# A change to a kernel

A Trainium2 kernel in raw Bass. Each change is traced through the code before it is run; then its result is given, and at the end why.

## The inputs

From the reference program:

~~~python
D_MODEL = 1024
BATCH = 1
SEQ = 256
DEPTH = 2
HEAD_DIM = 64
ROPE_DIM = HEAD_DIM // 4
ROPE_THETA = 500000.0
Q_BLOCK = 128
FOX_HEADS = D_MODEL // (2 * HEAD_DIM)
NSA_HEADS = D_MODEL // (2 * HEAD_DIM)
NSA_KV_GROUPS = 2
NSA_HPG = NSA_HEADS // NSA_KV_GROUPS
CMP_BLOCK = 32
CMP_STRIDE = 16
CMP_HIDDEN = 2 * HEAD_DIM
SLC_BLOCK = 64
SLC_TOPK = 16
WINDOW = 512
DIFF_HEADS = D_MODEL // (2 * HEAD_DIM)
MEM_TOKENS = 256
MEM_HEADS = 4
D_FF = 256 * math.ceil(8 * D_MODEL / 3 / 256)
N_EVEN = (DEPTH + 1) // 2
N_ODD = DEPTH // 2
RMS_EPS = 1e-6
FOX_W = FOX_HEADS * HEAD_DIM
NSA_W = NSA_HEADS * HEAD_DIM
NSA_KV_W = NSA_KV_GROUPS * HEAD_DIM
EVEN_SPLITS = (FOX_W, FOX_W, FOX_W, FOX_HEADS, NSA_W) + (NSA_KV_W,) * 6 + (3 * NSA_HEADS,)
EVEN_IN = sum(EVEN_SPLITS)
MIX_W = FOX_W + NSA_W
DIFF_QK_W = DIFF_HEADS * 2 * HEAD_DIM
DIFF_V_W = DIFF_HEADS * 2 * HEAD_DIM
ODD_IN = 2 * DIFF_QK_W + DIFF_V_W
MEM_W = MEM_HEADS * HEAD_DIM
GRID_W = 64
EPS = 1e-6
NA_HEADS = 8
def setup_inputs(seed=0):
    out = dict(first_inputs(seed))
    for name, value in second_inputs(seed + 1).items():
        if name != "x":
            out[name + "_2"] = value
    return out
def setup_inputs(seed=0):
    import zlib
    import numpy as np
    out = dict(_drawn_inputs(seed))
    spreads = {}
    factors = {'ev_cmp_pos_k': 8.0,
     'ev_cmp_pos_v': 3.152,
     'od_subln_g': 4.622,
     'ffn1_norm_2': 4.678,
     'na_q_norm_2': 8.0,
     'na_k_norm_2': 8.0,
     'na_rpb_2': 26.411,
     'gla_gf_bias_2': 55.808,
     'gla_gb_bias_2': 57.512,
     'gla_out_norm_2': 7.679,
     'mla_cq_norm_2': 8.0,
     'mla_ckv_norm_2': 6.295,
     'mla_q_norm_2': 8.0,
     'mla_k_norm_2': 8.0,
     'ffn2_norm_2': 4.799,
     'gla_gf_up_2': 8.0,
     'gla_gb_up_2': 8.0}
    for name, (base, spread) in spreads.items():
        noise = np.random.default_rng([zlib.crc32(name.encode()), seed]).standard_normal(out[name].shape)
        drawn = base * np.exp(spread * noise) if base else spread * noise
        out[name] = __import__('jax').numpy.asarray(drawn.astype(out[name].dtype))
    for name, factor in factors.items():
        out[name] = (out[name] * factor).astype(out[name].dtype)
    return out
~~~

## The kernel

This version passes the check below. Parts that the changes do not touch are left out, as marked.

~~~python
import itertools
import math
from collections import namedtuple
from contextlib import ExitStack
import numpy as np
import concourse.bass as bass
from concourse import mybir
F32 = mybir.dt.float32
F32R = mybir.dt.float32r
BF16 = mybir.dt.bfloat16
I32 = mybir.dt.int32
ALU = mybir.AluOpType
ACT = mybir.ActivationFunctionType
AX = mybir.AxisListType
P = 128
T = 256
TT = T // P
# ... lines 18 to 28 left out
NC = (T - CMP_BLOCK) // CMP_STRIDE + 1
# ... lines 30 to 34 left out
EV, at = {}, 0
# ... lines 36 to 43 left out
GRID_W = 64
# ... lines 45 to 53 left out
ZC, at = {}, 0
# ... lines 55 to 97 left out
    same = (p[:, None] // GLA_CHUNK) == (p[None, :] // GLA_CHUNK)
# ... lines 99 to 116 left out
        arrays.append(np.concatenate(cols, axis=1))
    return (*arrays, where)
def small_arrays(inputs):
    tiles, at_, row_of = [[], []], [0, 0], {}
# ... lines 121 to 153 left out
    def up(self, k=1):
        self.n += k
        return self.sem, k
    def now(self):
        return self.sem, self.n
# ... lines 159 to 164 left out
        self.held = False
        self.drained = start
# ... lines 167 to 174 left out
        self.groups, self.n = groups, n
# ... lines 176 to 192 left out
        self.at = self.asked = 0
# ... lines 194 to 263 left out
def program(nc, a, const_where, col_of, out):
    ctx = ExitStack()
    with ctx:
# ... lines 267 to 307 left out
        probs = sb("probs", [P, 2, 2, TT * T], over=("tmp", 0))
# ... lines 309 to 315 left out
        up = sb("up", [GLA_RANK + 1, 2, T])
# ... lines 317 to 323 left out
        bf_ident = sb("bf_ident", [P, P], BF16)
# ... lines 325 to 330 left out
        act_did = signal("act_did")
        dve_did = signal("dve_did")
        pool_did = signal("pool_did")
# ... lines 334 to 347 left out
        banks = [Bank(ctx.enter_context(nc.psum_tensor(f"bank{i}", [P, 512], F32)), dve_did.now()) for i in range(8)]
# ... lines 349 to 351 left out
        block = ctx.enter_context(nc.Block())
# ... lines 353 to 381 left out
            def _(sp):
                if i >= RAW_SLOTS:
                    sp.wait_ge(*units[i - RAW_SLOTS].used)
                for dst, src in u.parts(u.raw):
                    sp.dma_start(dst, src).then_inc(*slot_landed[slot].up(16))
            u.landed = slot_landed[slot].now()
            u.asked = turn["steps"]
        def part(i, pieces=1):
# ... lines 390 to 396 left out
                def _(dve):
                    dve.wait_ge(*rounded)
                    dve.tensor_tensor(lo_[:, cs], raw_[:, cs], hi[:, cs].bitcast(F32), ALU.subtract).then_inc(
                        *dve_did.up())
# ... lines 401 to 484 left out
        def to_T_steps(groups, nblk, src, dst, width=P, scale=None, group=2, dst_lo=None, ready=None, after=None,
                       times=None, on=None):
# ... lines 487 to 566 left out
        def unit_steps(h, k0, u, nk, c, n, pair, there, evac, at=None):
# ... lines 568 to 570 left out
        def tile_steps(tt, h, k0, u, nk, c, n, pair, there, evac, at=None):
# ... lines 572 to 575 left out
            for ka in range(0, kk, step):
                last = ka + step == kk
                @block.tensor
                def _(pe):
                    if there is not None and (ka == 0 or there(k0 + ka + step) is not there(k0 + ka)):
                        turned = there(k0 + ka + step)
                        pe.wait_ge(*turned.act)
                        pe.wait_ge(*turned.dve)
# ... lines 584 to 687 left out
        def power(dst, n, scale, squared=None, eps=EPS):
            @block.vector
            def _(dve):
                if squared is not None:
                    dve.wait_ge(*squared)
                dve.wait_ge(*dve_did.now())
                dve.tensor_scalar(dst, dst, scale, eps, ALU.mult, ALU.add).then_inc(*dve_did.up())
            @block.gpsimd
            def _(pool):
                pool.wait_ge(*dve_did.now())
                pool.tensor_tensor(dst, dst, C("minus_half")[:, 0:n], ALU.pow).then_inc(*pool_did.up())
        def rstd_rows(src, dst):
            start = marks()
            @block.scalar
            def _(act):
# ... lines 703 to 706 left out
                for tt in range(TT):
                    act.activation(sq[:, tt, :], src[:, tt, :], ACT.Square,
                                   accum_out=dst[:, tt:tt + 1]).then_inc(*act_did.up())
            power(dst, TT, 1.0 / D, act_did.now())
        def rstd_heads(*each):
# ... lines 712 to 724 left out
            for (src, dst, heads, w, squares), (v, done) in zip(each, squared):
                @block.vector
                def _(dve):
# ... lines 728 to 731 left out
                    for tt in range(TT):
                        dve.tensor_reduce(dst[:, tt * heads:(tt + 1) * heads], v[:, tt], AX.X,
                                          ALU.add).then_inc(*dve_did.up())
                power(dst, TT * heads, 1.0 / w)
        def scale_heads(dst, src, r, heads):
            w = src.shape[3]
            def part(eng, tt):
# ... lines 739 to 743 left out
            def _(dve):
                dve.wait_ge(*before.pe)
                dve.wait_ge(*before.act)
                dve.wait_ge(*before.dve)
                dve.wait_ge(*before.pool)
                part(dve, 0).then_inc(*dve_did.up())
            @block.gpsimd
            def _(pool):
# ... lines 752 to 754 left out
                pool.wait_ge(*before.pool)
                part(pool, 1).then_inc(*pool_did.up())
        attended = {}
        def flat(v):
            return v.rearrange("p (j w) -> p j w", j=2)
        def attention(groups, pT, after=None, plan=None):
            before = after or marks()
            st = [dict() for _ in groups]
            def view(i, j):
                return st[i]["banks"][j].t[:, :].rearrange("p (t k) -> p t k", t=TT)
            def tile(i, j, tt):
                n = groups[i]["n"]
                at = (T - n[0], T)[tt] if n[0] == P else tt * T
                return st[i]["banks"][j].t[:, at:at + n[tt]]
            def diagonal(i, j):
                return view(i, j)[:, :, P:T]
            def scores(i):
                g, s = groups[i], st[i]
                s["banks"] = [next_bank() for _ in range(2)]
                for bank in s["banks"]:
                    bank.held = True
                @block.tensor
                def _(pe):
                    for bank in s["banks"]:
                        pe.wait_ge(*bank.drained)
                    if i == 0:
                        pe.wait_ge(*before.act)
                        pe.wait_ge(*before.dve)
                        pe.wait_ge(*before.pool)
                    if g.get("keys"):
                        keys = g["keys"]()
                        pe.wait_ge(*keys.act)
                        pe.wait_ge(*keys.dve)
                    masked = g.get("mask") is not None
                    for tt in range(TT):
                        pairs = [g["qk"](j, tt) for j in range(2)]
                        for m in range(len(pairs[0])):
                            for j in range(2):
                                l, r = pairs[j][m]
                                mm = pe.matmul(tile(i, j, tt), l, r, start=(m == 0 and (tt == 0 or not masked)),
                                               stop=(m == len(pairs[j]) - 1 and not masked), skip_group_check=True)
                    if g.get("decay"):
                        for j in range(2):
                            l, r = g["decay"](j)
                            pe.matmul(st[i]["banks"][j].t[:, P:2 * T], l, r, start=False, stop=False, skip_group_check=True)
                    if masked:
                        for j in range(2):
                            w = g["mask"].shape[2]
                            mm = pe.matmul(diagonal(i, j) if w == P else view(i, j)[:, :, 0:w], bf_ident[:, :], g["mask"],
                                           start=False, stop=True, skip_group_check=True)
                    mm.then_inc(*pe_did.up())
                s["scored"] = pe_did.now()
            def maxed(i):
                g, s = groups[i], st[i]
                js = jobstat[:, i % 2, :]
                nmax = max(g["n"])
                s["maxed"] = []
                for j in range(2):
                    @block.vector
                    def _(dve):
                        dve.wait_ge(*s["scored"])
                        if i == 0 and j == 0:
                            dve.wait_ge(*before.pe)
                            dve.wait_ge(*before.act)
                            dve.wait_ge(*before.dve)
                            dve.wait_ge(*before.pool)
                        if g.get("bias"):
                            bias, there = g["bias"](j)
                            dve.wait_ge(*there)
                            if i > 1:
                                dve.wait_ge(*st[i - 2]["turned"][j])
                            dve.scalar_tensor_tensor(probs[:, i % 2, j, :].rearrange("p (t k) -> p t k", t=TT), view(i, j),
                                                     g["scale"], bias, ALU.mult, ALU.add).then_inc(*dve_did.up())
                            dve.wait_ge(*dve_did.now())
                            dve.tensor_reduce(js[:, 4 + 2 * j:6 + 2 * j],
                                              probs[:, i % 2, j, :].rearrange("p (t k) -> p t k", t=TT), AX.X, ALU.max,
                                              negate=True).then_inc(*dve_did.up())
                        else:
                            plain = g["scale"] == 1.0 and not g.get("guard")
                            peak = js[:, 4 + 2 * j:6 + 2 * j] if plain else js[:, 2 * j:2 * j + 2]
                            if g["n"][0] == g["n"][1]:
                                dve.tensor_reduce(peak, view(i, j)[:, :, 0:nmax], AX.X, ALU.max,
                                                  negate=True).then_inc(*dve_did.up())
                            else:
                                for tt in range(TT):
                                    dve.tensor_reduce(peak[:, tt:tt + 1], tile(i, j, tt), AX.X, ALU.max,
                                                      negate=True).then_inc(*dve_did.up())
                            if not plain:
                                dve.wait_ge(*dve_did.now())
                                if g.get("by_row"):
                                    dve.tensor_tensor(js[:, 4 + 2 * j:6 + 2 * j], peak, g["by_row"](j),
                                                      ALU.mult).then_inc(*dve_did.up())
                                else:
                                    dve.tensor_scalar(js[:, 4 + 2 * j:6 + 2 * j], peak, g["scale"], -NEG / 100, ALU.mult,
                                                      ALU.min).then_inc(*dve_did.up())
                    s["maxed"].append(dve_did.now())
            def exped(i):
                g, s = groups[i], st[i]
                js = jobstat[:, i % 2, :]
                s["exped"] = []
                for j in range(2):
                    @block.scalar
                    def _(act):
                        act.wait_ge(*s["maxed"][j])
                        if i == 0 and j == 0:
                            act.wait_ge(*before.pe)
                            act.wait_ge(*before.act)
                            act.wait_ge(*before.dve)
                            act.wait_ge(*before.pool)
                        if i > 1:
                            act.wait_ge(*st[i - 2]["turned"][j])
                        for tt in range(TT):
                            n = g["n"][tt]
                            p = probs[:, i % 2, j, tt * T:tt * T + n]
                            act.activation(p, p if g.get("bias") else tile(i, j, tt), ACT.Exp,
                                           bias=js[:, 4 + 2 * j + tt:5 + 2 * j + tt],
                                           scale=(1.0 if g.get("bias") else g["by_row"](j)[:, tt:tt + 1]
                                                  if g.get("by_row") else g["scale"]),
                                           accum_out=js[:, 8 + 2 * j + tt:9 + 2 * j + tt]).then_inc(*act_did.up())
                    s["exped"].append(act_did.now())
                    s["banks"][j].drained = s["maxed"][j] if g.get("bias") else s["exped"][j]
                    s["banks"][j].held = False
            def normed(i):
                g, s = groups[i], st[i]
                js = jobstat[:, i % 2, :]
                s["normed"] = []
                sums, recip = js[:, 8:12], js[:, 12:16]
                @block.vector
                def _(dve):
                    dve.wait_ge(*s["exped"][1])
# ... lines 885 to 889 left out
                    if g.get("mul"):
                        at, by = g["mul"]
                        r = js[:, 12 + at:16]
# ... lines 893 to 896 left out
                for j in range(2):
                    @block.vector
                    def _(dve):
                        r = js[:, 12 + 2 * j:14 + 2 * j]
                        for tt in range(TT):
                            p = probs[:, i % 2, j, tt * T:tt * T + g["n"][tt]]
                            dve.tensor_scalar(p, p, r[:, tt:tt + 1], None, ALU.mult).then_inc(*dve_did.up())
                    s["normed"].append(dve_did.now())
            def turned(i):
                g, s = groups[i], st[i]
                kw = g["kw"]
                s["turned"], s["tbanks"] = [], []
                for j in range(2):
                    bank = next_bank()
                    @block.tensor
                    def _(pe):
                        pe.wait_ge(*bank.drained)
                        pe.wait_ge(*s["normed"][j])
                        for n, (kb, tt) in enumerate(g["slots"]):
                            m = pe.transpose(bank.t[0:kw, n * P:(n + 1) * P],
                                             probs[:, i % 2, j, tt * T + kb * P:tt * T + kb * P + kw], ident)
                        m.then_inc(*pe_did.up())
                    s["turned"].append(pe_did.now())
                    s["tbanks"].append(bank)
            def copied(i):
                g, s = groups[i], st[i]
                kw, w = g["kw"], len(g["slots"]) * P
                @block.scalar
                def _(act):
                    act.wait_ge(*s["turned"][0])
                    act.copy(pT[0:kw, 0, 0:w], s["tbanks"][0].t[0:kw, 0:w]).then_inc(*act_did.up())
                s["tbanks"][0].drained = act_did.now()
                @block.vector
                def _(dve):
                    dve.wait_ge(*s["turned"][1])
                    dve.tensor_copy(pT[0:kw, 1, 0:w], s["tbanks"][1].t[0:kw, 0:w]).then_inc(*dve_did.up())
                s["tbanks"][1].drained = dve_did.now()
            def summed(i):
                g, s = groups[i], st[i]
                kw = g["kw"]
                first = g.get("first", True)
                bank = s["sum"] = next_bank() if first else st[i - 1]["sum"]
                bank.held = True
                by_key = [[(n, tt) for n, (b, tt) in enumerate(g["slots"]) if b == kb] for kb in range(g["keys_n"])]
                @block.tensor
                def _(pe):
# ... lines 943 to 950 left out
                    if g["by"] == "rows":
                        for tt in range(TT):
                            terms = [(j, n, b) for n, (b, t2) in enumerate(g["slots"]) if t2 == tt for j in range(2)]
                            for e, (j, n, b) in enumerate(terms):
                                m = pe.matmul(bank.t[:, tt * P:(tt + 1) * P], pT[0:kw, j, n * P:(n + 1) * P], g["v"](j, b),
                                              start=(e == 0), stop=(e == len(terms) - 1), skip_group_check=True)
# ... lines 957 to 976 left out
                    def _(act):
                        act.wait_ge(*full)
                        act.copy(g["out"], bank.t[:, 0:TT * P].rearrange("p (t w) -> p t w", t=TT)).then_inc(*act_did.up())
# ... lines 980 to 984 left out
                def _(act):
                    act.wait_ge(*full)
                    act.copy(hi, bank.t[:, 0:w]).then_inc(*act_did.up())
                @block.vector
                def _(dve):
                    dve.wait_ge(*act_did.now())
                    dve.tensor_tensor(lo, bank.t[:, 0:w], hi.bitcast(F32), ALU.subtract).then_inc(*dve_did.up())
# ... lines 992 to 1028 left out
        def ffn(ready, r, finish, following=None):
# ... lines 1030 to 1034 left out
            hid_done, turned, split, down_done = {}, {}, {}, {}
# ... lines 1036 to 1054 left out
            def hidden(c, tiles=range(TT)):
                full = pe_did.now()
                for tt in tiles:
# ... lines 1058 to 1069 left out
                    def _(dve):
                        dve.wait_ge(*act_did.now())
                        dve.wait_ge(*turn["normed"][tt])
                        if c >= 2:
                            dve.wait_ge(*turned[c - 2])
# ... lines 1075 to 1077 left out
            def transposes(c):
# ... lines 1079 to 1090 left out
                def _(act):
                    act.wait_ge(*turned[c])
                    if c >= 2:
                        act.wait_ge(*down_done[c - 2])
                    act.copy(ff_hi[:, c % 2, :, :], ps).then_inc(*act_did.up())
                @block.vector
                def _(dve):
                    dve.wait_ge(*act_did.now())
                    dve.tensor_tensor(ff_lo[:, c % 2, :, :], ps, ff_hi[:, c % 2, :, :].bitcast(F32),
                                      ALU.subtract).then_inc(*dve_did.up())
# ... lines 1101 to 1184 left out
        def add_half(tt, c, n, bank, full):
            @block.vector
            def _(dve):
                dve.wait_ge(*full)
                dve.wait_ge(*squares_read["x"])
                xs = x[:, tt, c:c + n]
                dve.scalar_tensor_tensor(xs, bank.t[:, :], 0.5, xs, ALU.mult, ALU.add).then_inc(*dve_did.up())
# ... lines 1192 to 1194 left out
        def begin_norm(src, col, r):
            start = marks()
            HALF = KD // 2
# ... lines 1198 to 1232 left out
            def rstd_tile(tt):
                @block.scalar
                def _(act):
                    act.wait_ge(*start.pool)
                    act.wait_ge(*x_ready[tt][1])
                    act.activation(sq[:, tt, :], src[:, tt, :], ACT.Square,
                                   accum_out=r[:, tt:tt + 1]).then_inc(*act_did.up())
# ... lines 1240 to 1279 left out
            def _(sp):
                sp.wait_ge(*gain_used[g])
                sp.dma_start(gain[:, g, :], src.partition_broadcast(P)).then_inc(*gain_landed[g].up(16))
# ... lines 1283 to 1285 left out
        class Sublayer:
# ... lines 1287 to 1289 left out
            def leave(self, tt, c, n, bank, full, between=None, half=None):
                src = bank.t[:, 0:n]
                if half is not None:
                    kept, there = half
                    @block.vector
                    def _(dve):
                        dve.wait_ge(*full)
                        dve.wait_ge(*there)
                        dve.tensor_tensor(o_buf[:, tt, c:c + n], src, kept[:, c:c + n], ALU.add).then_inc(*dve_did.up())
# ... lines 1299 to 1302 left out
                def _(act):
# ... lines 1304 to 1306 left out
                    act.activation(sq[:, tt, c:c + n], src, ACT.Square, scale=D ** -0.5,
                                   accum_out=stat[:, 56 + half * 2 + tt:57 + half * 2 + tt]).then_inc(*act_did.up())
# ... lines 1309 to 1329 left out
                def _(dve):
                    dve.wait_ge(*self.squared)
                    dve.scalar_tensor_tensor(stat[:, 60 + tt:61 + tt], stat[:, 56 + tt:57 + tt], EPS,
                                             stat[:, 58 + tt:59 + tt], ALU.add, ALU.add).then_inc(*dve_did.up())
                @block.gpsimd
                def _(pool):
                    pool.wait_ge(*dve_did.now())
                    pool.tensor_tensor(stat[:, 60 + tt:61 + tt], stat[:, 60 + tt:61 + tt], C("minus_half")[:, 0:1],
                                       ALU.pow).then_inc(*pool_did.up())
# ... lines 1339 to 1342 left out
                def _(dve):
                    dve.wait_ge(*squared)
                    dve.wait_ge(*landed)
                    dve.tensor_tensor(o_buf[:, tt, c:c + 512], src, gv[:, c:c + 512], ALU.mult).then_inc(*dve_did.up())
# ... lines 1347 to 1375 left out
        def _(sp):
            sp.dma_start(x[:, 0, :], a["x"][0, 0:P, :]).then_inc(*const_landed.up(16))
# ... lines 1378 to 1380 left out
        def _(sp):
            sp.dma_start(x[:, 1, :], a["x"][0, P:T, :]).then_inc(*second_landed.up(16))
# ... lines 1383 to 1385 left out
        def _(sp):
            sp.dma_start(const[:, FIRST:CONST_N], a["const"][:, FIRST:CONST_N]).then_inc(*more_landed.up(16))
        load_first(2)
        @block.sync
        def _(sp):
            sp.dma_start(early[:, :], a["early"]).then_inc(*late_landed.up(16))
            for at_, m in ((0, "k"), (HD, "k"), (2 * HD, "v")):
                sp.dma_start(w2_kv[:, at_:at_ + HD], a[f"ev_cmp_w2_{m}"][0]).then_inc(*late_landed.up(16))
            sp.dma_start(gate[:, :, :], a["mem"][0].rearrange("(t p) d -> p t d", p=P)).then_inc(*late_landed.up(16))
# ... lines 1395 to 1406 left out
        def _(dve):
            dve.wait_ge(*landed)
        @block.gpsimd
        def _(pool):
            pool.memset(rs[:, :], 1.0).then_inc(*pool_did.up())
        @block.scalar
        def _(act):
            act.wait_ge(*pool_did.now())
            act.activation(small[:, 0:1], rs[:, 31:32], ACT.Copy, scale=1.0).then_inc(*act_did.up())
            act.wait_ge(*landed)
        @block.gpsimd
        def _(pool):
            pool.wait_ge(*landed)
        bank = next_bank()
        @block.tensor
        def _(pe):
            pe.wait_ge(*landed)
            for tile in range(2):
                m = pe.transpose(bank.t[:, tile * P:(tile + 1) * P], rows[:, tile, :], ident)
            m.then_inc(*pe_did.up())
# ... lines 1427 to 1436 left out
        bank.drained = dve_did.now()
        @block.scalar
        def _(act):
            act.wait_ge(*bank.drained)
# ... lines 1441 to 1487 left out
        def _(dve):
            dve.tensor_copy(bf_ident[:, :], ident).then_inc(*dve_did.up())
# ... lines 1490 to 1500 left out
            def _(dve):
                dve.wait_ge(*more_landed.now())
                dve.tensor_copy(bf_causal[:, :], causal[:, 0:P]).then_inc(*dve_did.up())
                dve.tensor_copy(bf_short[:, 0:TT * NC], C("cmp")).then_inc(*dve_did.up())
                dve.tensor_copy(bf_window[:, :], C("na")).then_inc(*dve_did.up())
# ... lines 1506 to 1579 left out
                def _(act):
                    act.wait_ge(*full)
                    act.wait_ge(*mem_marks["normed"])
                    act.activation(memory_kv[l][:, tt, :], bank.t[:, 0:n], ACT.Copy, scale=r).then_inc(*act_did.up())
# ... lines 1584 to 1605 left out
        def half_of_o(k0, after, scale=None):
# ... lines 1607 to 1611 left out
        def even_mixer(post_gain):
# ... lines 1613 to 1629 left out
                def _(dve):
                    dve.wait_ge(*logged)
                    for m in range(3):
                        dve.tensor_copy(lf3[:, :, 32 * m:32 * m + FOX_H], lfs).then_inc(*dve_did.up())
# ... lines 1634 to 1689 left out
                def _(act):
                    act.wait_ge(*before.pe)
                    act.wait_ge(*before.act)
                    act.wait_ge(*before.dve)
                    act.activation(sgate, z[:, :, EV["gl"]:EV["gl"] + 3 * NSA_H], ACT.Sigmoid).then_inc(*act_did.up())
# ... lines 1695 to 1716 left out
            def compress():
# ... lines 1718 to 1745 left out
                        def _(dve):
                            dve.wait_ge(*pe_did.now())
                            dve.tensor_copy(wins[m][:, g, :], bank.t[:, 0:T]).then_inc(*dve_did.up())
# ... lines 1749 to 1769 left out
                    def _(dve):
                        dve.wait_ge(*before.pool)
                        dve.wait_ge(*pe_did.now())
                        dve.tensor_copy(pos_h, bank.t[:, 2 * NC:2 * NC + 1]).then_inc(*dve_did.up())
# ... lines 1774 to 1780 left out
                    def _(act):
                        act.wait_ge(*positioned)
                        act.activation(hidden, bank.t[:, 0:2 * NC], ACT.Gelu_apprx_tanh,
                                       bias=sq[:, 0, 64 + m:65 + m]).then_inc(*act_did.up())
# ... lines 1785 to 1788 left out
                for m, (hidden, active) in enumerate(inner):
                    bank = next_bank()
                    @block.tensor
                    def _(pe):
# ... lines 1793 to 1797 left out
                        else:
                            for g in range(2):
                                mm = pe.matmul(bank.t[0:NC, g * HD:(g + 1) * HD], hidden[:, g * NC:(g + 1) * NC],
# ... lines 1801 to 1815 left out
                def _(act):
                    act.wait_ge(*full)
                    act.copy(half_out[tt][:, c:c + n], bank.t[:, 0:n]).then_inc(*act_did.up())
                bank.drained = there[f"half {tt} {c}"] = act_did.now()
            def side():
                HALF = KD // 2
# ... lines 1822 to 1850 left out
                last = memory_multiply(1, HALF, 0)
# ... lines 1852 to 1937 left out
        def diff_mixer(post_gain):
# ... lines 1939 to 1992 left out
            def norm_steps(half):
# ... lines 1994 to 1998 left out
                def _(act):
                    act.wait_ge(*before.act)
                    act.wait_ge(*before.dve)
                    for tt in range(TT):
                        act.activation(v[:, tt], o[:, tt], ACT.Square).then_inc(*act_did.up())
# ... lines 2004 to 2006 left out
                def _(dve):
                    dve.wait_ge(*squared)
                    for tt in range(TT):
                        dve.tensor_reduce(r[:, tt * HH:(tt + 1) * HH], v[:, tt], AX.X, ALU.add).then_inc(*dve_did.up())
# ... lines 2011 to 2051 left out
        def memory_attention(l, products, post_gain):
# ... lines 2053 to 2055 left out
            queried, turned_q, scored, peaked, exped, scaled, copied, summed = ({} for _ in range(8))
# ... lines 2057 to 2072 left out
                def _(dve):
                    dve.wait_ge(*full)
                    dve.wait_ge(*turn["normed"][tt])
                    dve.tensor_scalar(z[:, tt, 0:W], bank.t[:, 0:W], rs[:, tt:tt + 1], None,
                                      ALU.mult).then_inc(*dve_did.up())
# ... lines 2078 to 2090 left out
                    def _(dve):
                        dve.wait_ge(*pe_did.now())
                        dve.tensor_scalar(qT[:, 0:PAIRS, ts_], ps, HD ** -0.5, None, ALU.mult).then_inc(*dve_did.up())
# ... lines 2094 to 2096 left out
                    def _(act):
                        act.wait_ge(*pe_did.now())
                        act.activation(qT[:, 0:PAIRS, ts_], ps, ACT.Copy, scale=HD ** -0.5).then_inc(*act_did.up())
# ... lines 2100 to 2118 left out
            def peak(tt, j):
                @block.vector
                def _(dve):
                    dve.wait_ge(*scored[tt])
                    dve.tensor_reduce(jobstat[:, tt, 2 * j:2 * j + 2],
                                      banks_of[tt, j].t[:, :].rearrange("p (h k) -> p h k", h=PAIRS), AX.X, ALU.max,
                                      negate=True).then_inc(*dve_did.up())
                peaked[tt, j] = dve_did.now()
            def powers(tt, j):
                bank = banks_of[tt, j]
                @block.scalar
                def _(act):
                    act.wait_ge(*peaked[tt, j])
                    for hp in range(PAIRS):
                        h = 2 * j + hp
                        act.activation(p_of(tt, j, hp), bank.t[:, hp * T:(hp + 1) * T], ACT.Exp,
                                       bias=jobstat[:, tt, h:h + 1], scale=1.0,
                                       accum_out=jobstat[:, tt, 4 + h:5 + h]).then_inc(*act_did.up())
                exped[tt, j] = bank.drained = act_did.now()
                bank.held = False
            def normalise(tt, j):
                @block.vector
                def _(dve):
                    dve.wait_ge(*exped[tt, j])
# ... lines 2143 to 2164 left out
                    def _(act):
                        act.wait_ge(*full)
                        act.copy(pT_of(tt, j), bank.t[:, :]).then_inc(*act_did.up())
# ... lines 2168 to 2170 left out
                def _(dve):
                    dve.wait_ge(*full)
                    dve.tensor_copy(pT_of(tt, j), bank.t[:, :]).then_inc(*dve_did.up())
                copied[tt, j] = bank.drained = dve_did.now()
            def values(tt):
                bank, ts_ = next_bank(), slice(tt * P, (tt + 1) * P)
                @block.tensor
                def _(pe):
# ... lines 2179 to 2181 left out
                    for hp in range(PAIRS):
                        for kb in range(2):
                            for j in range(2):
                                at, n = W + (2 * hp + j) * HD, 2 * hp + kb
                                m = pe.matmul(bank.t[j * HD:(j + 1) * HD, hp * P:(hp + 1) * P], kv[:, kb, at:at + HD],
                                              pT_of(tt, j)[:, n * P:(n + 1) * P], start=(kb == 0), stop=(kb == 1),
                                              skip_group_check=True)
# ... lines 2189 to 2191 left out
                def _(act):
                    act.wait_ge(*pe_did.now())
                    act.copy(h_hi[:, 0:PAIRS, ts_], ps).then_inc(*act_did.up())
                @block.vector
                def _(dve):
                    dve.wait_ge(*act_did.now())
                    dve.tensor_tensor(h_lo[:, 0:PAIRS, ts_], ps, h_hi[:, 0:PAIRS, ts_].bitcast(F32),
                                      ALU.subtract).then_inc(*dve_did.up())
# ... lines 2200 to 2262 left out
            for bank in banks[4:8]:
                bank.held = True
# ... lines 2265 to 2294 left out
        def load_bias(l, h):
# ... lines 2296 to 2298 left out
            def _(sp):
# ... lines 2300 to 2303 left out
                for qr in range(rows_n):
                    tt, part = qr // 2, (qr % 2) * GRID_W
# ... lines 2306 to 2309 left out
                    sp.dma_start(bias_h[s][part:part + GRID_W, tt, :].rearrange("p (r c) -> p r c", r=rows_n),
# ... lines 2311 to 2314 left out
            def _(act):
                act.wait_ge(*after.pe)
                act.wait_ge(*after.act)
                act.wait_ge(*after.dve)
                act.activation(dst, src, ACT.Silu).then_inc(*act_did.up())
        gate_there, gate_used, mixed, last = {}, {}, {}, {}
        def start_gates(before, chunks=chunked(D)):
            def gates(tt, c, n, bank, full):
                @block.scalar
                def _(act):
                    act.wait_ge(*full)
                    act.wait_ge(*gate_used.get((tt, c), before.dve))
                    act.activation(gate[:, tt, c:c + n], bank.t[:, 0:n], ACT.Sigmoid,
                                   scale=rs[:, tt:tt + 1]).then_inc(*act_did.up())
                bank.drained = gate_there[(tt, c)] = act_did.now()
            fillers.append(gemm_steps(h_in, KD, chunks, gates, before))
        def start_branch(i, ready):
            before = marks()
            def mix(tt, c, n, bank, full):
                mine, sum_ = gate[:, tt, c:c + n], o_buf[:, tt, c:c + n]
                @block.vector
                def _(dve):
                    dve.wait_ge(*full)
                    dve.wait_ge(*gate_there[(tt, c)])
                    dve.wait_ge(*before.dve)
                    dve.tensor_tensor(sum_ if i == 0 else mine, bank.t[:, 0:n], mine, ALU.mult).then_inc(*dve_did.up())
                bank.drained = dve_did.now()
                if i == 0:
                    gate_used[(tt, c)] = mixed[(tt, c)] = dve_did.now()
                    return
                @block.gpsimd
                def _(pool):
                    pool.wait_ge(*dve_did.now())
                    pool.wait_ge(*mixed[(tt, c)])
                    pool.tensor_tensor(sum_, sum_, mine, ALU.add).then_inc(*pool_did.up())
                gate_used[(tt, c)] = mixed[(tt, c)] = pool_did.now()
                if i == 2:
                    last[tt, c] = pool_did.now()
            fillers.append(gemm_steps(y_in, 4, chunked(D), mix, ready, isinstance(ready, Ready)))
        def project(l, ready):
            turn["pieces"] = 2
            to_z = to_sbuf(lambda tt, c, n: z[:, tt, c:c + n], rs_of(0))
            q, k = heads_of(ZC["naq"], NA_H), heads_of(ZC["nak"], NA_H)
            rq, rk = rs[:, 2:2 + TT * NA_H], stat[:, 16:16 + TT * NA_H]
            normed = []
            def evac(tt, c, n, bank, full):
                to_z(tt, c, n, bank, full)
                if tt < TT - 1:
# ... lines 2363 to 2382 left out
            turned = Marks(pe_did.now(), act_did.now(), dve_did.now(), normed[0].pool)
            fill(4)
            return turned, normed
        def neighborhood(l, after, projected):
# ... lines 2387 to 2391 left out
            for hp in range(NA_H // 2):
# ... lines 2393 to 2396 left out
                groups.append(dict(qk=qk, n=(T, T), mask=WINDOW, scale=HD ** -0.5, kw=P, slots=EVERY, keys_n=2, by="halves",
                                   bias=lambda j, hp=hp: (bias_h[(2 * hp + j) % 4], bias_there[2 * hp + j]),
                                   scored=(lambda hp=hp: reload(hp)) if hp < 2 else None,
# ... lines 2400 to 2408 left out
        def gated_linear(l):
# ... lines 2410 to 2415 left out
            def _(sp):
# ... lines 2417 to 2420 left out
                for d, (w, b, _) in enumerate(dirs):
# ... lines 2422 to 2424 left out
            def _(pool):
# ... lines 2426 to 2429 left out
                pool.memset(lowT, 1.0).then_inc(*pool_did.up())
            to_T(2, lambda d, tt: z[:, tt, dirs[d][2]:dirs[d][2] + GLA_RANK],
                 lambda d, n: kT[0:GLA_RANK, 6 + d:6 + d + n, :], width=GLA_RANK, fills=GLA_FILLS[0],
                 after=Marks(begun.pe, begun.act, begun.dve, pool_did.now()))
# ... lines 2434 to 2440 left out
            for tt, bank in enumerate(pair):
# ... lines 2442 to 2462 left out
            for tt in range(TT):
                for d in range(2):
# ... lines 2465 to 2490 left out
                    def _(act):
# ... lines 2492 to 2496 left out
                        act.activation(e_pos[:, i, :], bs, ACT.Exp).then_inc(*act_did.up())
                        act.activation(e_neg[:, i, :], bs, ACT.Exp, scale=-1.0).then_inc(*act_did.up())
                        act.activation(e_end[:, i, :], te, ACT.Exp).then_inc(*act_did.up())
# ... lines 2500 to 2516 left out
            def _(act):
                act.wait_ge(*pe_did.now())
                act.wait_ge(*before.dve)
                act.activation(dec, bank.t[:, 0:16], ACT.Exp).then_inc(*act_did.up())
# ... lines 2521 to 2541 left out
            def _(pool):
# ... lines 2543 to 2546 left out
                for tt in range(TT):
                    pool.memset(sq[:, tt, 0:2 * T], 0.0).then_inc(*pool_did.up())
                for tt in range(TT):
                    for d in range(2):
                        i = tt * 2 + d
                        pool.tensor_tensor(kend[:, i, :], zk(tt), e_end[:, i, :], ALU.mult).then_inc(*pool_did.up())
                pool.wait_ge(*pool_did.now())
                pool.memset(kT[:, :, :], 0.0).then_inc(*pool_did.up())
                pool.memset(spare[:, 4:8, :], 0.0).then_inc(*pool_did.up())
# ... lines 2556 to 2566 left out
            turned = marks()
# ... lines 2568 to 2571 left out
            def add_states(some):
                for d, c, nxt, slot in some:
# ... lines 2574 to 2598 left out
                    else:
                        @block.vector
                        def _(dve):
# ... lines 2602 to 2607 left out
                            for at, src in spots:
                                col = (d * NP2 + at[1]) * NCH + c
                                dve.scalar_tensor_tensor(states[slot][at], states[state[(d, c)]][at],
                                                         dec[at[0], col:col + 1], src, ALU.mult,
                                                         ALU.add).then_inc(*dve_did.up())
# ... lines 2613 to 2616 left out
            for d in range(2):
                for par in range(2):
# ... lines 2619 to 2621 left out
                    def _(pe):
                        pe.wait_ge(*bank.drained)
                        pe.wait_ge(*turned.act)
                        pe.wait_ge(*turned.dve)
                        pe.wait_ge(*turned.pool)
# ... lines 2627 to 2634 left out
                    def _(dve):
                        dve.wait_ge(*pe_did.now())
                        dve.wait_ge(*turned.pe)
                        dve.wait_ge(*turned.act)
                        dve.wait_ge(*turned.dve)
                        dve.wait_ge(*turned.pool)
# ... lines 2641 to 2651 left out
            masked = dve_did.now()
# ... lines 2653 to 2660 left out
            for tt, bank in enumerate(sums):
                @block.tensor
                def _(pe):
                    pe.wait_ge(*bank.drained)
                    pe.wait_ge(*masked)
# ... lines 2666 to 2698 left out
            def _(act):
                act.wait_ge(*summed.pe)
                act.wait_ge(*summed.dve)
                for tt in range(TT):
                    act.activation(squares[:, tt], ov[:, tt], ACT.Square).then_inc(*act_did.up())
            squared = act_did.now()
            done = {}
            def norm_powers():
                @block.vector
                def _(dve):
                    dve.wait_ge(*squared)
                    for tt in range(TT):
                        dve.tensor_reduce(r[:, tt * GLA_H:(tt + 1) * GLA_H], squares[:, tt], AX.X,
                                          ALU.add).then_inc(*dve_did.up())
# ... lines 2713 to 2745 left out
        def latent_turn(l, after):
# ... lines 2747 to 2756 left out
            def _(act):
# ... lines 2758 to 2761 left out
                for tt in range(TT):
                    act.activation(z[:, tt, 1280:1280 + MLA_ROPE], kr[:, tt, :], ACT.Square,
                                   accum_out=kr_sum[:, tt:tt + 1]).then_inc(*act_did.up())
# ... lines 2765 to 2768 left out
            def _(pool):
# ... lines 2770 to 2772 left out
                for tt in range(TT):
                    pool.tensor_copy(k_rope[:, tt],
                                     kr[:, tt, :].unsqueeze(1).broadcast_to([P, MLA_H, MLA_ROPE])).then_inc(*pool_did.up())
            roped = pool_did.now()
            return split, kr_turned, roped
        def latent(l, split, kr_turned, roped, latents_normed, linear_summed, norm_powers, norm_scales, turn_linear):
# ... lines 2779 to 2789 left out
            def evac_q(tt, c, n, bank, full):
                hp, r = c // n, rs[:, 24 + tt:25 + tt]
                ps = bank.t[:, 0:n].rearrange("p (j w) -> p j w", j=2)
                plain, turned = pair_of(q, tt, hp), q_rope[:, tt, 2 * hp:2 * hp + 2]
# ... lines 2794 to 2901 left out
            def _(dve):
                dve.wait_ge(*q_squared)
                for tt in range(TT):
                    dve.tensor_reduce(r_q[:, tt * MLA_H:(tt + 1) * MLA_H], q_squares[:, tt], AX.X,
                                      ALU.add).then_inc(*dve_did.up())
# ... lines 2907 to 2959 left out
            def _(dve):
                dve.wait_ge(*full)
                dve.wait_ge(*squares_read["x"])
                xs = x[:, tt, c:c + n]
                dve.tensor_tensor(xs, xs, bank.t[:, 0:n], ALU.add).then_inc(*dve_did.up())
# ... lines 2965 to 3031 left out
~~~

## The check

Each version is built for the chip and then run in the instruction-level simulator with its race detector on. The run must end, and the outputs must be finite and agree with the reference within bounds. A version can fail by a data race, a semaphore race, a deadlock, NaN or inf, wrong values, a read of memory that it has not written, or a refusal by the build. The simulator fills memory that was never written with NaN and refuses most reads of bytes that still belong to an earlier tile. The race detector takes semaphore waits and drains, with what follows from them, as order. Queue order serves between TensorE's matmuls and transposes, except in the row-tile case below; on another engine it does not order a compute instruction's write after an earlier compute instruction's read, whatever the distance. It also counts as data races, when nothing orders them, two engines on one PSUM bank and 32-partition quadrant, reads included; two matmuls from different row tiles of one tiling mode into one bank and quadrant; and two Pool instructions in which different Q7 cores both read or both write the same 16 partitions, the cores being counted from each operand's start partition. A wait on an engine's compute instruction covers its earlier compute instructions. Most reads of SBUF or PSUM bytes last written under another tensor's name are refused, padding included.

## Change 1, to the kernel above

~~~diff
--- before.py
+++ after.py
@@ -762,12 +762,15 @@
             st = [dict() for _ in groups]
             def view(i, j):
                 return st[i]["banks"][j].t[:, :].rearrange("p (t k) -> p t k", t=TT)
+            def by_tile(i):
+                return groups[i]["n"] == (P, T)
+            def heads_in(i, tt):
+                n = groups[i]["n"][tt]
+                return st[i]["banks"][tt].t[:, 0:2 * n].rearrange("p (j k) -> p j k", j=2)
             def tile(i, j, tt):
-                n = groups[i]["n"]
-                at = (T - n[0], T)[tt] if n[0] == P else tt * T
-                return st[i]["banks"][j].t[:, at:at + n[tt]]
-            def diagonal(i, j):
-                return view(i, j)[:, :, P:T]
+                if by_tile(i):
+                    return heads_in(i, tt)[:, j, :]
+                return view(i, j)[:, tt, 0:groups[i]["n"][tt]]
             def scores(i):
                 g, s = groups[i], st[i]
                 s["banks"] = [next_bank() for _ in range(2)]
@@ -791,17 +794,19 @@
                         for m in range(len(pairs[0])):
                             for j in range(2):
                                 l, r = pairs[j][m]
-                                mm = pe.matmul(tile(i, j, tt), l, r, start=(m == 0 and (tt == 0 or not masked)),
+                                begins = (j if by_tile(i) else tt) == 0
+                                mm = pe.matmul(tile(i, j, tt), l, r, start=(m == 0 and (begins or not masked)),
                                                stop=(m == len(pairs[j]) - 1 and not masked), skip_group_check=True)
                     if g.get("decay"):
                         for j in range(2):
                             l, r = g["decay"](j)
-                            pe.matmul(st[i]["banks"][j].t[:, P:2 * T], l, r, start=False, stop=False, skip_group_check=True)
+                            for tt, part in enumerate((r[:, 0:P], r[:, P:P + T])):
+                                pe.matmul(tile(i, j, tt), l, part, start=False, stop=False, skip_group_check=True)
                     if masked:
-                        for j in range(2):
+                        for b in range(2):
                             w = g["mask"].shape[2]
-                            mm = pe.matmul(diagonal(i, j) if w == P else view(i, j)[:, :, 0:w], bf_ident[:, :], g["mask"],
-                                           start=False, stop=True, skip_group_check=True)
+                            mm = pe.matmul(heads_in(i, b)[:, :, -w:] if by_tile(i) else view(i, b)[:, :, 0:w], bf_ident[:, :],
+                                           g["mask"], start=False, stop=True, skip_group_check=True)
                     mm.then_inc(*pe_did.up())
                 s["scored"] = pe_did.now()
             def maxed(i):
@@ -809,6 +814,20 @@
                 js = jobstat[:, i % 2, :]
                 nmax = max(g["n"])
                 s["maxed"] = []
+                if by_tile(i):
+                    for tt in range(TT):
+                        @block.vector
+                        def _(dve):
+                            dve.wait_ge(*s["scored"])
+                            if i == 0 and tt == 0:
+                                dve.wait_ge(*before.pe)
+                                dve.wait_ge(*before.act)
+                                dve.wait_ge(*before.dve)
+                                dve.wait_ge(*before.pool)
+                            dve.tensor_reduce(js[:, 4 + tt:8:2], heads_in(i, tt), AX.X, ALU.max,
+                                              negate=True).then_inc(*dve_did.up())
+                        s["maxed"].append(dve_did.now())
+                    return
                 for j in range(2):
                     @block.vector
                     def _(dve):
@@ -852,6 +871,27 @@
                 g, s = groups[i], st[i]
                 js = jobstat[:, i % 2, :]
                 s["exped"] = []
+                if by_tile(i):
+                    for tt in range(TT):
+                        n = g["n"][tt]
+                        @block.scalar
+                        def _(act):
+                            act.wait_ge(*s["maxed"][tt])
+                            if i == 0 and tt == 0:
+                                act.wait_ge(*before.pe)
+                                act.wait_ge(*before.act)
+                                act.wait_ge(*before.dve)
+                                act.wait_ge(*before.pool)
+                            for j in range(2):
+                                if i > 1:
+                                    act.wait_ge(*st[i - 2]["turned"][j])
+                                act.activation(probs[:, i % 2, j, tt * T:tt * T + n], tile(i, j, tt), ACT.Exp,
+                                               bias=js[:, 4 + 2 * j + tt:5 + 2 * j + tt], scale=1.0,
+                                               accum_out=js[:, 8 + 2 * j + tt:9 + 2 * j + tt]).then_inc(*act_did.up())
+                        s["exped"].append(act_did.now())
+                        s["banks"][tt].drained = s["exped"][tt]
+                        s["banks"][tt].held = False
+                    return
                 for j in range(2):
                     @block.scalar
                     def _(act):
~~~

### Trace

1. Hunks in order.
- Hunk 1: adds `by_tile` (true for `n == (P, T)`) and `heads_in`. For such groups `banks[tt]` now holds both heads: head j at columns `j*n:(j+1)*n`. `diagonal` is removed.
- Hunk 2: `start` uses `begins`; the decay matmul is split per tile; the mask matmul goes to `heads_in(i, b)[:, :, -w:]`. Semaphore `pe_did` is unchanged.
- Hunk 3: a by-tile `maxed` with one reduce per bank into `js[:, 4 + tt:8:2]`.
- Hunk 4: a by-tile `exped` with `scale=1.0`, which sets `drained` and `held` per tile.

2. Layout with P=128, T=256. Bank 0 (tt=0, n=128): head 0 in columns 0:128, head 1 in 128:256. Bank 1 (tt=1, n=256): head 0 in 0:256, head 1 in 256:512. Everything fits 512 fp32. For other groups, `view(i, j)[:, tt, 0:n]` is columns `tt*256 : tt*256+n`, equal to the old `tt * T` case. A group with `n[0] == P` and `n[1] != T` would move, and the group definitions for those mixers are left out.

3. Order of the score matmuls. The loops are `for tt`, `for m`, `for j`, with `l, r = pairs[j][m]`. For tt=0, m=0 the queue holds (j=0, bank 0, columns 0:128), then (j=1, bank 0, columns 128:256). For m=1 the same pair follows, and tt=1 repeats it on bank 1. Before the change, consecutive j went to `banks[0]` and `banks[1]`. Now they go back to back into one bank, with all 128 query partitions, so all four quadrants are shared. No wait stands between them; the only waits precede the loop.

4. Are the two heads in different row tiles? The Trainium skill, "TensorE: Matmul & The Clock Gate", states that the row tile position follows the partition at which `lhsT` and `rhs` start, and that small-K matmuls in distinct row groups run concurrently. `HEAD_DIM = 64`, and a group covers two heads. The printed code shows the pair packing: `qT[:, 0:PAIRS, ts_]` holds head pairs over 128 partitions, `for hp in range(NA_H // 2)` builds one group per pair, and `values` writes `bank.t[j * HD:(j + 1) * HD, hp * P:(hp + 1) * P]`, placing head j at partitions `j*64`. `memory_attention` keeps `banks_of[tt, j]`, a separate bank per j with the `hp` heads sharing it, which is the arrangement that keeps partition halves in separate banks. The `qk` lambdas themselves are left out. With pairs transposed 128 wide, head 0 contracts over partitions 0:64 and head 1 over 64:128, which are row tiles 0 and 64 of one 64-row mode.

5. Consequence. The Trainium skill, "PSUM — Partial Sum Buffer", states that different row tiles may not access one bank at the same time, that software must synchronise them, and that such writes were measured to collide. The check withholds queue order across row tiles and counts two such matmuls into one bank and quadrant as a data race. Disjoint columns (0:128 against 128:256) do not help, since the unit is bank and quadrant. The conflict appears at i=0, tt=0, m=0 of the first group with `n == (P, T)`, on every schedule. Such groups exist: the old `tile` had an `n[0] == P` branch and the decay wrote `P:2 * T`, 128 plus 256 columns.

6. Start flags, masked by-tile group. `begins` is `j == 0`. On bank 0, (m=0, j=0) has start=True and clears the bank's bits; (m=0, j=1) has start=False, finds clear bits and overwrites; later m accumulate. Bank 1 behaves alike. In issue order the sums are right. For an unmasked by-tile group with more than one m, j=1's start would clear head 0's bits before m=1, so head 0's first term would be overwritten. Whether such a group exists is in the left-out lines; causal groups of shape (128, 256) need the diagonal mask, so this stays secondary.

7. Decay. The old output `P:2 * T` was 384 wide: tile 0 at 128:256, tile 1 at 256:512. The new parts `r[:, 0:P]` and `r[:, P:P + T]` are 128 and 256 wide and match `tile(i, j, 0)` and `tile(i, j, 1)`. The bits were set by the score matmuls, so the terms add. `l = g["decay"](j)` may also start on different partitions per j (`lf3[:, :, 32 * m:32 * m + FOX_H]` suggests small K); the order is j0 bank 0, j0 bank 1, j1 bank 0, j1 bank 1, another candidate for the same conflict, later than step 5.

8. Mask. With w=128, bank 0 gives `heads_in[:, :, -128:]`, columns 0:128 and 128:256; bank 1 gives 128:256 and 384:512, the diagonal blocks. Output shape [128, 2, 128] matches the old. Axis 1 of `g["mask"]` meant tt and now means j; both were diagonal blocks taking one causal pattern (`bf_causal` is `causal[:, 0:P]`). The mask's construction is left out. `mm.then_inc` remains on the last matmul, and matmuls complete in program order.

9. `maxed`. tt=0 writes columns 4, 6; tt=1 writes 5, 7. `exped` reads `4 + 2 * j + tt`: (0,0)=4, (1,0)=6, (0,1)=5, (1,1)=7, which agrees. The read covers 0:256 of bank 0 and 0:512 of bank 1, all written after `s["scored"]`. The write to `js` slot `i % 2` follows exped(i-2) through normed(i-2)'s `dve.wait_ge(*s["exped"][1])`, given the left-out plan order. The new branch drops `g["scale"]`, `guard` and `by_row`; a by-tile group with a scale other than 1.0 would give wrong values. Those definitions are left out, and the error would surface only at the final comparison.

10. Banks between DVE and ACT. ACT reads bank 0 after `maxed[0]` while DVE reads bank 1; ACT reads bank 1 after `maxed[1]`. No bank is shared at once. `drained = exped[tt]` covers the ACT reads and, through the wait, the DVE read.

11. `probs`. Each Exp for head j waits on `st[i - 2]["turned"][j]` when i > 1; at i=2 that is group 0's transposes out of slot 0. `normed` waits on `exped[1]`, which covers all four activations. `turned` waits on `normed[j]`. These close.

12. Weighing. The semaphore waits, indices and flags of the new branches hold. The fault met first is step 5: heads 0 and 1 write one bank on all quadrants with no wait, where the old code gave each its own bank. It depends on the heads starting at partitions 0 and 64, which the printed pair layout supports while the `qk` lines are left out. The dropped scale and the unmasked start case are only possible and come later. The forecast is a data race at the first by-tile score matmuls.

Verdict before the run: it fails with a data race (chance of passing: 17 in 100).

### Result

The version failed with a data race.

~~~text
PsumBankConflict: PSUM bank conflict (core 0): PE WRITE(bank5) and the earlier PE WRITE(bank5) both use PSUM bank 5, partitions 0-31, and nothing orders them: the earlier instruction is PE instruction #247 and engine PE is only synchronized with PE instructions through #240. PSUM collision: two Tensor Engine matmuls from different row tiles (stationary operands at SBUF partitions 0 and 64, tiling mode 64x128) write the same PSUM bank quadrant (partitions 0-127 and 0-127) without ordering. The PE array runs different row tiles of one tiling mode concurrently; on trn2 this is NRT error 1004 (PSUM_COLLISION) at 4 or more fp32 columns per matmul and silently wrong sums at 1-2 columns.
Prior Instruction I-1159 :  PE Matmult wait:S[pool_did]>=3 out=[dt.float32@bank5_set:[[512, 128], [1, 128]]] in=[dt.float32@kT_64_set:[[2048, 64], [1, 128]], dt.float32@qT_63_set:[[2048, 64], [1, 128]]] start_tensor_calc=True stop_tensor_calc=False tile_size=(64, 128) tile_position=(0, 0) 
Current Instruction I-1160 :  PE Matmult out=[dt.float32@bank5_set+128:[[512, 128], [1, 128]]] in=[dt.float32@kT_64_set+131072:[[2048, 64], [1, 128]], dt.float32@qT_63_set+131072:[[2048, 64], [1, 128]]] start_tensor_calc=False stop_tensor_calc=False tile_size=(64, 128) tile_position=(64, 0) 
~~~

## Trying a fix

Step 5 found this fault. I-1159 is head 0 at `tile_position=(0, 0)`, I-1160 head 1 at `(64, 0)`, both in bank5, columns 0 and 128 on; PE was synchronized only through #240, the earlier write is #247. Step 7's decay order needs the same cure: one wait between complete heads.

~~~diff
--- before.py
+++ after.py
@@ -790,17 +790,21 @@
                         pe.wait_ge(*keys.dve)
                     masked = g.get("mask") is not None
-                    for tt in range(TT):
-                        pairs = [g["qk"](j, tt) for j in range(2)]
-                        for m in range(len(pairs[0])):
-                            for j in range(2):
-                                l, r = pairs[j][m]
-                                begins = (j if by_tile(i) else tt) == 0
-                                mm = pe.matmul(tile(i, j, tt), l, r, start=(m == 0 and (begins or not masked)),
-                                               stop=(m == len(pairs[j]) - 1 and not masked), skip_group_check=True)
-                    if g.get("decay"):
-                        for j in range(2):
-                            l, r = g["decay"](j)
-                            for tt, part in enumerate((r[:, 0:P], r[:, P:P + T])):
-                                pe.matmul(tile(i, j, tt), l, part, start=False, stop=False, skip_group_check=True)
+                    for heads in ((0,), (1,)) if by_tile(i) else ((0, 1),):
+                        if heads == (1,):
+                            mm.then_inc(*pe_did.up())
+                            pe.wait_ge(*pe_did.now())
+                        for tt in range(TT):
+                            pairs = {j: g["qk"](j, tt) for j in heads}
+                            for m in range(len(pairs[heads[0]])):
+                                for j in heads:
+                                    l, r = pairs[j][m]
+                                    begins = (j if by_tile(i) else tt) == 0
+                                    mm = pe.matmul(tile(i, j, tt), l, r, start=(m == 0 and (begins or not masked)),
+                                                   stop=(m == len(pairs[j]) - 1 and not masked), skip_group_check=True)
+                        if g.get("decay"):
+                            for j in heads:
+                                l, r = g["decay"](j)
+                                for tt, part in enumerate((r[:, 0:P], r[:, P:P + T])):
+                                    mm = pe.matmul(tile(i, j, tt), l, part, start=False, stop=False, skip_group_check=True)
                     if masked:
                         for b in range(2):
~~~

Head 0's scores and decay on both banks complete before head 1's first matmul, so no two row tiles meet unordered. Within a head the order stays that of the old code, and head 1 still overwrites columns whose bits head 0's start cleared. The extra `pe_did` increment is on the last head 0 matmul and precedes its wait, so no deadlock is expected. The main remaining risk is the dropped `g["scale"]` or `by_row` in a by-tile group, defined in left-out lines. Chance of passing: 84 in 100.

The patched version passed the check.

The patched version passes, though it was not run on a chip. The patch cures the fault and keeps one bank per tile; it gives up the overlap of the two heads' matmuls. "Step 7's decay order needs the same cure" guesses at left-out operands: step 7 calls them only a candidate, and no run tested the decay order alone. The kept `scale=1.0` led to no failure. No other printed place needs mending.

## Why change 1 failed

The deciding rule is in the Trainium skill, "PSUM — Partial Sum Buffer": different row tiles may not write one bank and quadrant at once, and software must order them. Before the change, `st[i]["banks"][j].t[:, at:at + n[tt]]` kept each head's score matmuls in a bank of their own. A chip would be harmed: the page and the message give the collision error for matmuls of this width (not run on a chip).

The trace in hindsight. Steps 3 to 5 decided it: j=0 and j=1 in one bank with no wait.

Step 4 inferred partitions 0 and 64 while the `qk` lines were left out; the message confirms them and the 64x128 mode.

The second faults supposed in steps 6, 7 and 9 rested on left-out lines. In the patched version head 0's terms are complete before head 1's start could clear its bits, and the decay matmuls of the two heads are parted by the wait. Whether either was a fault before was not run alone. The dropped `g["scale"]` is still dropped, and the patched version passes with it, so it does no harm to the values checked.

To carry over. When a change regroups matmul outputs among PSUM banks, find the start partition of the operands of every matmul that now shares a bank. Matmuls from different row tiles of one tiling mode need separate banks or quadrants, or a wait or an explicit drain between them; disjoint columns are not enough.
